# A change to a kernel

A Trainium2 kernel in Tile. Each change is traced through the code before it is run; then its result is given, and at the end why.

## The inputs

From the reference program:

~~~python
D_MODEL = 1024
BATCH = 1
SEQ = 1024
DEPTH = 1
N_META = 16
HGRN_HEAD_V = 128
HGRN_WIDTH = D_MODEL // 2
HGRN_HEADS = HGRN_WIDTH // HGRN_HEAD_V
HGRN_EXPAND = 128
HGRN_KDIM = HGRN_HEADS * HGRN_EXPAND
CHUNK = 64
POOL_WINDOWS = (2, 4, 8, 16)
POOL_GROUPS = len(POOL_WINDOWS)
POOL_WIDTH = D_MODEL // 2
POOL_GROUP_DIM = POOL_WIDTH // POOL_GROUPS
D_FF = 2816
CONV_WIDTH = 3
EPS = 1e-6
LOG_FLOOR = 1e-30
SPLITS = (HGRN_KDIM, HGRN_KDIM, HGRN_WIDTH, HGRN_WIDTH, POOL_WIDTH, D_MODEL, D_MODEL)
IN_COLS = sum(SPLITS)
kernel_name = "hybrid_hgrn2_pool_convffn_trunk"
_drawn_inputs = setup_inputs
def setup_inputs(seed: int = 0) -> dict:
    key = jax.random.key(seed)
    ks = jax.random.split(key, 24)
    nrm = lambda k, shape, s: jax.random.normal(k, shape, jnp.float32) * s
    gain = lambda k, shape: 1.0 + nrm(k, shape, 0.05)
    return {
        "x": nrm(ks[0], (BATCH, SEQ, D_MODEL), 1.0),
        "meta_tokens": nrm(ks[1], (N_META, D_MODEL), 1.0),
        "mix_norm_pre": gain(ks[2], (DEPTH, D_MODEL)),
        "mix_norm_post": gain(ks[3], (DEPTH, D_MODEL)),
        "w_in": nrm(ks[4], (DEPTH, D_MODEL, IN_COLS), D_MODEL ** -0.5),
        "hgrn_lower_bounds": nrm(ks[5], (DEPTH, HGRN_KDIM), 0.5),
        "hgrn_out_norm": gain(ks[6], (DEPTH, HGRN_WIDTH)),
        "w_branch_hgrn": nrm(ks[7], (DEPTH, HGRN_WIDTH, D_MODEL), HGRN_WIDTH ** -0.5),
        "pool_proj": nrm(ks[8], (DEPTH, POOL_GROUPS, POOL_GROUP_DIM, POOL_GROUP_DIM), POOL_GROUP_DIM ** -0.5),
        "pool_scale": gain(ks[9], (DEPTH, POOL_WIDTH)),
        "w_branch_pool": nrm(ks[10], (DEPTH, POOL_WIDTH, D_MODEL), POOL_WIDTH ** -0.5),
        "w_out": nrm(ks[11], (DEPTH, D_MODEL, D_MODEL), D_MODEL ** -0.5),
        "ffn_norm_pre": gain(ks[12], (DEPTH, D_MODEL)),
        "ffn_norm_post": gain(ks[13], (DEPTH, D_MODEL)),
        "ffn_w_gate": nrm(ks[14], (DEPTH, D_MODEL, D_FF), D_MODEL ** -0.5),
        "ffn_w_up": nrm(ks[15], (DEPTH, D_MODEL, D_FF), D_MODEL ** -0.5),
        "ffn_conv_w": nrm(ks[16], (DEPTH, CONV_WIDTH, D_FF), CONV_WIDTH ** -0.5),
        "ffn_conv_b": nrm(ks[17], (DEPTH, D_FF), 0.02),
        "ffn_w_down": nrm(ks[18], (DEPTH, D_FF, D_MODEL), D_FF ** -0.5),
    }
def setup_inputs(seed=0):
    import zlib
    import numpy as np
    out = dict(_drawn_inputs(seed))
    spreads = {}
    factors = {'ffn_conv_b': 4.908}
    for name, (base, spread) in spreads.items():
        noise = np.random.default_rng([zlib.crc32(name.encode()), seed]).standard_normal(out[name].shape)
        drawn = base * np.exp(spread * noise) if base else spread * noise
        out[name] = __import__('jax').numpy.asarray(drawn.astype(out[name].dtype))
    for name, factor in factors.items():
        out[name] = (out[name] * factor).astype(out[name].dtype)
    return out
~~~

## The kernel

This version passes the check below. Parts that the changes do not touch are left out, as marked.

~~~python
from contextlib import ExitStack
import concourse.bass as bass
import concourse.tile as tile
from concourse import mybir
from concourse.masks import make_identity
from concourse._compat import with_exitstack
F32 = mybir.dt.float32
F32R = mybir.dt.float32r
U8 = mybir.dt.uint8
AF = mybir.ActivationFunctionType
ALU = mybir.AluOpType
P = 128
D = 1024
SEQ = 1024
NM = 16
L = SEQ + NM
KD = D // P
HALO = 2
T0 = NM - HALO
TQ = L - T0
CW = TQ // 3
HEADS = 4
B = 32
NCH = 8
FF = 2816
KF = FF // P
POOL_WINDOWS = (2, 4, 8, 16)
EPS = 1e-6
LOG_FLOOR = 1e-30
LSPLIT = 2.0 ** -60
LUP = 2.0 ** 60
KT = 6
HT = 514
EARLY = 4
EARLY_G = 2
SUMS_AT = {5: (2,), 6: (2, 1), 8: (3,), 9: (1, 3), 10: (1, 4), 11: (4, 0), 12: (0, 0)}
FM_SLOTS = 24
NRAW = 3
ZA = 4
AHEAD = 3
ORDER = ("F0 c0 Q0 h0 F1 h0 c1 Q1 h0 h1 F2 h1 c2 h0 Q2 h1 h2 G2 h0 h1 h2 h0 F3 h0 h2 c3 PV0 h1 h2 h1 Q3 h3 h1 "
         "h3 h1 PV1 h3 sp0 PV2 h2 h3 sa1 sp1 sp2 PP0 h2 PV3 h2 h3 sp3 PP1 h0 G3 h3 PP2 h3 PP3 BB0 h2 BB1 BB2 "
         "sa2 BB3 h3 BB4 BB5 sa0 sa3 BA0 BA1 BB6 BA2 BB7 BA3 BA4 BA5 BA6 BA7")
POOLED = ("e1k.0 e1k.3 kdmul.2 kdmul.3 kdsub.2 lk32.1 lk4.1 lk64.0 lq16.1 lq16.3 lq32.0 lq32.1 lq32.2 lq4.0 "
          "lq64.0 lq64.3 lq8.0 lq8.1 lq8.2 osg.2 qsmul.2 qsmul.3 sub2.2 sub32.1 sub4.1 sub8.1 sub8.3 wBA2 wBA6 "
          "wBA7 wBB2 wF0 wF2 wF3 wPP2 wPV0 wPV1 wPV2 wPV3 wQ0 wQ1 wQ3").split()
TRUNC = False
CH_ALL = [(0, 348), (348, 346), (694, 346)]
CH_Q = [(0, CW), (CW, CW), (2 * CW, CW)]
@with_exitstack
def trunk_kernel(ctx: ExitStack, tc: tile.TileContext, x, meta_tokens, mix_norm_pre,
                 mix_norm_post, w_in, hgrn_lower_bounds, hgrn_out_norm, w_branch_hgrn,
                 pool_proj, pool_scale, w_branch_pool, w_out, ffn_norm_pre, ffn_norm_post,
                 ffn_w_gate, ffn_w_up, ffn_conv_w, ffn_conv_b, ffn_w_down, out):
    nc = tc.nc
    act, dve, pool_e, pe = nc.scalar, nc.vector, nc.gpsimd, nc.tensor
    cnt = [0]
    const = ctx.enter_context(tc.tile_pool(name="const", bufs=1))
    upool = ctx.enter_context(tc.tile_pool(name="upool", bufs=2))
    wst = ctx.enter_context(tc.tile_pool(name="wst", bufs=3))
    sm = ctx.enter_context(tc.tile_pool(name="sm", bufs=4))
    PSUM = bass.MemoryType.PSUM
    stage = {}
    def open_pool(key, bufs, space=bass.MemoryType.SB):
        stage[key] = ExitStack()
        cnt[0] += 1
        stage[key, "p"] = stage[key].enter_context(
            tc.tile_pool(name=f"{key}{cnt[0]}", bufs=bufs, space=space, reuse_waits="tile"))
    def close_pool(*keys):
        for key in keys:
            stage[key].close()
    dram = ctx.enter_context(tc.tile_pool(name="dram", bufs=1, space=bass.MemoryType.DRAM))
    def nm(s):
        cnt[0] += 1
        return f"{s}_{cnt[0]}"
    def slot(n, dtype=F32, name="s"):
        return stage["fm", "p"].tile([P, n], dtype, tag="fm", name=nm(name), padded_shape=[P, L])
    def ubig(dtype, name, n=KD * L):
        return upool.tile([P, n], dtype, tag="u", name=nm(name), padded_shape=[P, KD * L])
    def bank(name="ps"):
        return stage["ps", "p"].tile([P, 512], F32, tag="ps", name=nm(name))
    def pair(name):
        return stage["pf", "p"].tile([P, 1024], F32, tag="pf", name=nm(name))
    def pair_banks(name="pt"):
        t = pair(name)
        return t[:, :512], t[:, 512:]
    def wraw_tile():
        return wst.tile([P, 1024], F32, tag="wraw", name=nm("wraw"), bufs=NRAW)
    def small(shape, name, tag, bufs=4):
        return sm.tile(shape, F32, tag=tag, name=nm(name), bufs=bufs)
    def rr(a):
        return a.bitcast(F32)
    open_pool("fm", FM_SLOTS)
    open_pool("ps", 8, PSUM)
    eps_t = const.tile([P, 1], F32, name="eps_t")
    dve.memset(eps_t, EPS)
    act.activation(small([P, 1], "std", "ns"), eps_t, AF.Sqrt)
    ident = const.tile([P, P], F32, name="ident")
    make_identity(nc, ident)
    onesm = const.tile([P, P], F32, name="onesm")
    pool_e.memset(onesm, 1.0 / P)
    def gain_bc(src, name):
        t = slot(D, name=name)
        nc.sync.dma_start(t, src[0].partition_broadcast(P))
        return t
    def wsplit(src, n_k, n_c, eng=dve):
        raw = wst.tile([P, n_k * n_c], F32, tag="wraw", name=nm("wraw"), bufs=NRAW, padded_shape=[P, 1024])
        nc.sync.dma_start(raw.rearrange("p (k c) -> p k c", k=n_k), src)
        hi = wst.tile([P, n_k * n_c], F32R, tag="whi", name=nm("whi"), padded_shape=[P, 1024])
        lo = wst.tile([P, n_k * n_c], F32R, tag="wlo", name=nm("wlo"), padded_shape=[P, 1024])
        act.copy(hi, raw)
        eng.tensor_tensor(lo, raw, rr(hi), ALU.subtract)
        return (hi.rearrange("p (k c) -> p k c", k=n_k), lo.rearrange("p (k c) -> p k c", k=n_k))
    class Loader:
        def __init__(self, srcs, get=wsplit):
            self.srcs, self.get, self.got, self.at = srcs, get, [], 0
            self.ahead()
        def ahead(self):
            while len(self.got) < min(len(self.srcs), self.at + AHEAD):
                self.got.append(self.get(*self.srcs[len(self.got)]))
        def next(self):
            self.at += 1
            return self.got[self.at - 1]
    def wblock(w, k0, n_k, c0, n_c):
        return w[k0 * P : (k0 + n_k) * P, c0 : c0 + n_c].rearrange("(k p) c -> p k c", p=P)
    def mm3(ps, a, b, first, last):
        (ahi, alo), (bhi, blo) = a, b
        pe.matmul(ps, ahi, bhi, start=first, stop=False)
        pe.matmul(ps, ahi, blo, start=False, stop=False)
        pe.matmul(ps, alo, bhi, start=False, stop=last)
    def proj(w, col, n_k, xs, chunks, ws=None, name="pj"):
        if ws is None:
            ws = wsplit(wblock(w, 0, n_k, col, P), n_k, P)
        whi, wlo = ws
        banks = [bank(name) for _ in chunks]
        for k in range(n_k):
            for (lo, n), ps in zip(chunks, banks):
                xhi, xlo = xs(k, lo, n)
                pe.matmul(ps[:, :n], whi[:, k, :], xhi, start=(k == 0), stop=False)
                pe.matmul(ps[:, :n], whi[:, k, :], xlo, start=False, stop=False)
            for (lo, n), ps in zip(chunks, banks):
                xhi, _ = xs(k, lo, n)
                pe.matmul(ps[:, :n], wlo[:, k, :], xhi, start=False, stop=(k == n_k - 1))
        return banks
    class Strassen:
        ORDER = ("P1", "P2", "P6", "P5", "P3", "P7", "P4")
        MOVING = dict(P1="b11", P2="b21", P3="b22", P4="t4", P5="t1", P6="t2", P7="t3")
        def __init__(self, units, run, early, quarters, span, put, whole):
            self.units, self.run, self.early, self.bq = units, run, early, quarters
            self.span, self.put, self.whole = span, put, whole
            self.raws, self.sums, self.p1s, self.halves = {}, {}, {}, {}
            self.seq = []
            for e in range(0, early, 2):
                self.seq += [(e, "P1"), (e + 1, "P1"), (e, "P2"), (e + 1, "P2")]
            for u in run:
                self.seq += [(u, p) for p in self.ORDER if u >= early or p not in ("P1", "P2")]
            self.got, self.at, self.prompt = [], 0, []
        def ahead(self, n):
            while len(self.got) < min(len(self.seq), self.at + n):
                i = len(self.got)
                if i % 2 == 0:
                    self.hi = wst.tile([P, 1024], F32R, tag="whi", name=nm("whi"))
                    self.lo = wst.tile([P, 1024], F32R, tag="wlo", name=nm("wlo"))
                hi, lo = (t[:, (i % 2) * 512 : (i % 2) * 512 + 512].rearrange("p (k c) -> p k c", k=4)
                          for t in (self.hi, self.lo))
                src = self.operand(*self.seq[i])
                act.copy(hi, src)
                (pool_e if 4 <= i < 2 * self.early else dve).tensor_tensor(lo, src, rr(hi), ALU.subtract)
                self.got.append((hi, lo))
        def load_first(self, u):
            w, c = self.units[u]
            t = wraw_tile()
            nc.sync.dma_start(t.rearrange("p (k c) -> p k c", k=KD), wblock(w, 0, KD, c, P))
            v = t.rearrange("p (k c) -> p k c", k=KD)
            self.raws[u, "first"] = (v[:, :4], v[:, 4:])
        def load_unit(self, u):
            if (u, "raw") in self.raws:
                return
            w, c = self.units[u]
            ab = []
            for h in range(2):
                t = wraw_tile()
                v = t.rearrange("p (k c) -> p k c", k=4)
                self.loaded = nc.sync.dma_start(v, wblock(w, 4 * h, 4, c, 2 * P))
                ab.append(v)
            a11, a21, a12, a22 = ab[0][:, :, :P], ab[0][:, :, P:], ab[1][:, :, :P], ab[1][:, :, P:]
            self.raws[u, "raw"] = (a11, a12, a22)
            sa, sb = slot(1024, name="swa"), slot(1024, name="swb")
            s1, s2, s3, s4 = (t[:, i * 512 : (i + 1) * 512].rearrange("p (k c) -> p k c", k=4)
                              for t in (sa, sb) for i in range(2))
            pool_e.tensor_tensor(s1, a21, a22, ALU.add)
            pool_e.tensor_tensor(s2, s1, a11, ALU.subtract)
            pool_e.tensor_tensor(s3, a11, a21, ALU.subtract)
            pool_e.tensor_tensor(s4, a12, s2, ALU.subtract)
            self.sums[u] = (s1, s2, s3, s4)
        def operand(self, u, p):
            if (u, "first") in self.raws and p in ("P1", "P2"):
                return self.raws[u, "first"][p == "P2"]
            if p in ("P1", "P2", "P4"):
                return self.raws[u, "raw"][("P1", "P2", "P4").index(p)]
            return self.sums[u][("P5", "P6", "P7", "P3").index(p)]
        def product(self, u, p, then=None):
            assert self.seq[self.at] == (u, p)
            x = pair(p)
            self.at += 1
            whi, wlo = self.got[self.at - 1]
            q = self.MOVING[p]
            c0, o0, n = self.span(u)
            cuts = [(c0, o0, 512 - o0), (c0 + 512 - o0, 512, n - 512 + o0)][: 1 + (n + o0 > 512)]
            for k in range(4):
                xh, xl = (self.bq[q + h][k * len(self.bq[q + h]) // 4] for h in "hl")
                kk = k % xh.shape[1]
                xh, xl = xh[:, kk, :], xl[:, kk, :]
                for c, o, w in cuts:
                    pe.matmul(x[:, o : o + w], whi[:, k, :], xh[:, c : c + w], start=(k == 0), stop=False)
                    pe.matmul(x[:, o : o + w], whi[:, k, :], xl[:, c : c + w], start=False, stop=False)
                for c, o, w in cuts:
                    pe.matmul(x[:, o : o + w], wlo[:, k, :], xh[:, c : c + w], start=False, stop=(k == 3))
            x = x[:, o0 : o0 + n]
            if then and self.prompt:
                then(x)
                self.ahead(self.prompt.pop(0) - self.at)
                return x
            self.ahead(4)
            if then:
                then(x)
            return x
        def half(self, key, i, n, name):
            if key not in self.halves:
                self.halves[key] = slot(2 * HT, name=name)
            return self.halves[key][:, i * HT : i * HT + n]
        def begin(self):
            self.load_first(0)
            self.load_first(1)
            self.ahead(4)
            self.load_first(2)
            self.load_first(3)
        def first(self, u):
            n = self.span(u)[2]
            key = (("e", u // 2), u % 2) if u < self.early else (("u", u), 0)
            self.p1s[u] = self.half(*key, n, "p1")
            return (lambda: self.product(u, "P1", lambda x: act.copy(self.p1s[u], x)),
                    lambda: self.product(u, "P2", lambda x: self.put(u, 0, 0, self.p1s[u], x)))
        def start_pair(self, e):
            p = [self.first(e + i) for i in range(2)]
            if e + 2 >= self.early:
                self.load_unit(self.run[0])
            return p
        def rest(self, u):
            u2 = self.p1s[u]
            dve.tensor_tensor(u2, u2, self.product(u, "P6"), ALU.add)
            x5 = self.product(u, "P5")
            self.put(u, 0, 1, u2, x5, self.product(u, "P3"))
            self.whole(u, 0)
            dve.tensor_tensor(u2, u2, self.product(u, "P7"), ALU.add)
            self.put(u, 1, 1, u2, x5)
            self.put(u, 1, 0, u2, self.product(u, "P4"))
            self.whole(u, 1)
        def finish(self):
            for i, u in enumerate(self.run):
                if i + 1 < len(self.run):
                    self.load_unit(self.run[i + 1])
                if u >= self.early:
                    for f in self.first(u):
                        f()
                self.rest(u)
    def halves_tmp(n):
        t = slot(8 * n, name=nm("tt"))
        return [t[:, i * 4 * n : (i + 1) * 4 * n].rearrange("p (k t) -> p k t", k=4) for i in range(2)]
    def parts(q, d, bq):
        n = 4 // len(bq[q])
        return [(slice(i * n, (i + 1) * n), t[:, :, d]) for i, t in enumerate(bq[q])]
    def put(q, src, d, eng, bq=None):
        for (ks, hi), (_, lo) in zip(parts(q + "h", d, bq or fq), parts(q + "l", d, bq or fq)):
            act.copy(hi, src[:, ks])
            eng.tensor_tensor(lo, src[:, ks], rr(hi), ALU.subtract)
    def row_rstd(ssq, rows, tag):
        std = small([P, 1], "std", tag + "s")
        act.activation(std[:rows], ssq[:rows], AF.Sqrt, bias=eps_t[:rows], scale=1.0 / D)
        rstd = small([P, 1], "rstd", tag + "r")
        dve.reciprocal(rstd[:rows], std[:rows])
        return rstd
    def norm_steps(row, rows, gbc):
        ssq = small([P, 1], "ssq", "nq")
        un = slot(D, name="un")
        act.activation(un[:rows], row[:rows], AF.Square, accum_out=ssq[:rows])
        rstd = row_rstd(ssq, rows, "n")
        yield un
        for j in range(2):
            n = slice(j * 512, (j + 1) * 512)
            dve.scalar_tensor_tensor(un[:rows, n], row[:rows, n], rstd[:rows], gbc[:rows, n], ALU.mult, ALU.mult)
            yield un
    def norm_rows(row, rows, gbc):
        return list(norm_steps(row, rows, gbc))[-1]
    def feature_steps(un, rows, uhi, ulo, t_at, more=None):
        for j in range(2):
            pt = bank("pt")
# ... lines 298 to 308 left out
    def to_features(*args):
        for _ in feature_steps(*args):
            pass
# ... lines 312 to 314 left out
    WIN = w_in[0]
    CQ, CF, CI, CG, CV, CA, CB = 0, 512, 1024, 1536, 2048, 2560, 3584
    row_tiles = [(0, NM)] + [(NM + P * i, P) for i in range(NCH)]
    def load_row(t0, rows):
        row = slot(D, name="row")
        src = meta_tokens[:, :] if t0 == 0 else x[0, t0 - NM : t0 - NM + rows, :]
        nc.sync.dma_start(row[:rows], src)
        return row
    def load_wi(j):
        raw = slot(1024, name="wiraw")
        nc.sync.dma_start(raw.rearrange("p (k c) -> p k c", k=2), wblock(WIN, 2 * j, 2, CI, 512))
        return raw
# ... lines 327 to 333 left out
    NPR = 4 * KF + 3 * HEADS
    for at, n, src in ((0, 3 * KF, ffn_conv_w[0].rearrange("j (f p) -> (j f) p", p=P)),
                       (3 * KF, KF, ffn_conv_b[0].rearrange("(f p) -> f p", p=P)),
                       (4 * KF, HEADS, hgrn_lower_bounds[0].rearrange("(h p) -> h p", p=P)),
                       (4 * KF + HEADS, HEADS, hgrn_out_norm[0].rearrange("(h p) -> h p", p=P)),
                       (4 * KF + 2 * HEADS, HEADS, pool_scale[0].rearrange("(h p) -> h p", p=P))):
        nc.sync.dma_start(prow[at : at + n], src)
    par = const.tile([P, NPR], F32, name="par")
    cvw = par[:, : 3 * KF].rearrange("p (j f) -> p j f", j=3)
    cvb = par[:, 3 * KF : 4 * KF]
    lbt, ong, psc = (par[:, 4 * KF + i * HEADS : 4 * KF + (i + 1) * HEADS] for i in range(3))
    lb = const.tile([P, HEADS], F32, name="lb")
    oml = const.tile([P, HEADS], F32, name="oml")
    def params():
        pt = bank("pp")
        pe.transpose(pt[:, :NPR], prow[:NPR], ident[:NPR, :NPR])
        dve.tensor_copy(par, pt[:, :NPR])
        gam = const.tile([P, HEADS], F32, name="gam")
        gsum = const.tile([P, HEADS], F32, name="gsum")
        dve.tensor_tensor(gam, lbt, lbt, ALU.subtract)
        act.activation(gam, gam, AF.Exp)
        dve.reciprocal(gsum, gam)
        dve.tensor_tensor(gam, gam, gsum, ALU.mult)
        dve.tensor_tensor(lb, gam, gam, ALU.subtract)
        dve.tensor_scalar(lb, lb, 0.0, 1.0, ALU.max, ALU.min)
        dve.tensor_scalar(oml, lb, -1.0, 1.0, ALU.mult, ALU.add)
    again = const.tile([P, L], U8, name="again")
    pool_e.memset(again, 1)
    pool_e.memset(again[:, 0:1], 0)
    pool_e.memset(again[:, NM:].rearrange("p (c t) -> p c t", c=NCH)[:, :, 0:1], 0)
    ones1 = slot(P, name="ones1")
    dve.memset(ones1[:1], 1.0)
    g1 = slot(D, name="g1")
    junk_bank = bank("pj")
    def warm(n):
        for _ in range(n):
            pe.matmul(junk_bank[:, :P], onesm, ident, start=True, stop=True)
    warm(2)
    gps = [bank("pg1") for _ in range(2)]
    for j in range(2):
        pe.matmul(gps[j], ones1[:1], g1row[:1, j * 512 : (j + 1) * 512], start=True, stop=True)
    wi = []
    def split_wi(raw):
        if len(wi) < 3:
            hi, lo = (wst.tile([P, 1024], F32R, tag=t, name=nm(t)) for t in ("whi", "wlo"))
        else:
            hi, lo = slot(1024, F32R, "wihi"), slot(1024, F32R, "wilo")
        act.copy(hi, raw)
        dve.tensor_tensor(lo, raw, rr(hi), ALU.subtract)
        wi.append((hi, lo))
    def v_mm(ps, t0, k):
        hi, lo = wi[k // 2]
        c = slice((k % 2) * 512, (k % 2) * 512 + 512)
        mm3(ps[:, :], (uhi[:, k, t0 : t0 + P], ulo[:, k, t0 : t0 + P]), (hi[:, c], lo[:, c]), k == 0, k == KD - 1)
    def v_out(ps, t0):
        if t0 == 0:
            act.copy(vmeta[:NM], ps[:NM, :])
        else:
            v = slot(512, name="v")
            act.copy(v, ps)
            nc.sync.dma_start(vd[(t0 - NM) // P], v)
    uns = {}
    def v_norm(i):
        if i < len(vtiles):
            uns[i] = norm_rows(rows_in[i], vtiles[i][1], g1)
    t12 = {}
    def sums_of(t0):
        a = slice(t0 - 512, t0 - 512 + P)
        t1, t2 = t12[a.start] = halves_tmp(P)
        def more(j, src):
            if j == 0:
                dve.tensor_tensor(t1, src, rr(uhi[:, :4, a]), ALU.subtract)
                dve.tensor_tensor(t1, t1, rr(ulo[:, :4, a]), ALU.subtract)
            else:
                dve.tensor_tensor(t2, src, t1, ALU.subtract)
        return more
    def v_feat(i):
        if i < len(vtiles):
            t0, rows = vtiles[i]
            to_features(uns[i], rows, uhi, ulo, t0, sums_of(t0) if t0 >= NM + 5 * P else None)
    vd = dram.tile([NCH, P, 512], F32, name="vscr")
    vmeta = const.tile([P, 512], F32, name="vmeta")
    LEVELS = (2, 4, 8, 16)
    masks = {}
    mbase = const.tile([P, B], U8, name="mbase")
    mtmps = slot(P + len(LEVELS) * P // 2, name="mtmps")
    mtmp = mtmps[:, :P]
    def own_blocks(dst, src, n):
        for i in range(P // B):
            r = slice(i * B, (i + 1) * B)
            pool_e.tensor_copy(dst[r], src[r, i * n : (i + 1) * n])
    pool_e.memset(mtmp, 1.0)
    pool_e.affine_select(out=mtmp, in_=mtmp, compare_op=ALU.is_ge, fill=0.0, base=0,
                         pattern=[[-2, P // 2], [0, 2]], channel_multiplier=1)
    pool_e.affine_select(out=mtmp, in_=mtmp, compare_op=ALU.is_ge, fill=0.0, base=0,
                         pattern=[[2, P // 2], [1, 2]], channel_multiplier=-1)
    own_blocks(mbase, mtmp, B)
    for i, h in enumerate(LEVELS):
        mt = mtmps[:, P + i * P // 2 : P + (i + 1) * P // 2]
        pool_e.memset(mt, 1.0)
        pool_e.affine_select(out=mt, in_=mt, compare_op=ALU.is_ge, fill=0.0, base=0,
                             pattern=[[-2 * h, P // (2 * h)], [0, h]], channel_multiplier=1)
        pool_e.affine_select(out=mt, in_=mt, compare_op=ALU.is_ge, fill=0.0, base=h - 1,
                             pattern=[[2 * h, P // (2 * h)], [0, h]], channel_multiplier=-1)
        masks[h] = const.tile([P, B // 2], U8, name=f"mask{h}")
        own_blocks(masks[h], mt, B // 2)
    def V(c, h):
        return heads[h]["v"][:, c * P : (c + 1) * P]
    def u_all(k, lo, n):
        return uhi[:, k, lo : lo + n], ulo[:, k, lo : lo + n]
    def u_q(k, lo, n):
        return uhi[:, k, T0 + lo : T0 + lo + n], ulo[:, k, T0 + lo : T0 + lo + n]
    def blocks(t, lo, h):
        return t[:, lo:L].rearrange("p (b two h) -> p b two h", two=2, h=h)
    heads = [dict() for _ in range(HEADS)]
    def eng(op):
        return pool_e if op in POOLED else dve
    sgs = {}
    def post_f(h, pf):
        kk, b, f, f2 = slot(L, name="kk"), slot(L, name="b"), slot(L, name="f"), slot(L, name="f2")
        for (lo, n), ps in zip(CH_ALL, pf):
            act.activation(f[:, lo : lo + n], ps[:, :n], AF.Sigmoid)
            act.activation(kk[:, lo : lo + n], ps[:, :n], AF.Sigmoid, scale=-1.0)
        return lambda: chain_f(h, kk, b, f, f2)
    def chain_f(h, kk, b, f, f2):
        dve.tensor_scalar(f, f, oml[:, h : h + 1], lb[:, h : h + 1], ALU.mult, ALU.add)
        dve.tensor_scalar(f2, f, LOG_FLOOR, LSPLIT, ALU.max, ALU.min)
        dve.tensor_scalar(f, f, LSPLIT, None, ALU.max)
        act.activation(f2, f2, AF.Ln, scale=LUP)
        act.activation(f, f, AF.Ln)
        eng(f"lf.{h}").tensor_tensor(f, f, f2, ALU.add)
        dve.tensor_tensor_scan(b, again, f, 0.0, ALU.mult, ALU.add)
        heads[h].update(kk=kk, b=b, f=f)
    def post_q(h, pq):
        q = slot(L, name="q")
        for (lo, n), ps in zip(CH_ALL, pq):
            act.activation(q[:, lo : lo + n], ps[:, :n], AF.Copy, scale=oml[:, h : h + 1])
        heads[h]["q"] = q
    def head_steps(h):
        q, kk, b, lf = (heads[h][z] for z in ("q", "kk", "b", "f"))
        heads[h]["v"] = slot(NCH * P, name="vh")
        nc.sync.dma_start(heads[h]["v"].rearrange("p (c v) -> p c v", c=NCH),
                          vd[:, :, h * P : (h + 1) * P].rearrange("c p v -> p c v"))
        sc = slot(NCH * P, name="sc")
        scm = small([NM, NM], "scm", "scm", 2)
        pool_e.memset(sc, 0.0)
        near = small([P, NCH * B], "near", "near", 2)
        pool_e.memset(near, 0.0)
        pool_e.memset(scm, 0.0)
        def level_in(lv):
            lo = 0 if 2 * lv <= NM else NM
            nb = (L - lo) // (2 * lv)
            d = slot(L, name="d")
# ... lines 487 to 495 left out
        def level_mm(lv, qk):
            ps = bank("sl")
            half = lv >= B
            for c in range(NCH):
                t = NM + c * P
                if half:
                    for i in range(P // (2 * lv)):
                        s, n = t + 2 * lv * i, 2 * lv * i
# ... lines 504 to 506 left out
                for i in range(P // B):
                    own = qk[:, t + i * B : t + (i + 1) * B]
                    rhs = own.rearrange("p (b two h) -> p b two h", two=2, h=lv)[:, :, 1, :]
                    pe.matmul(ps[i * B : (i + 1) * B, c * B // 2 : (c + 1) * B // 2], own, rhs, start=True, stop=True)
            pm = None
            if 2 * lv <= NM:
                pm = bank("sm")
# ... lines 514 to 516 left out
        def level_out(lv, ps, pm):
            if lv >= B:
                o3 = sc.rearrange("p (c t) -> p c t", c=NCH)
                p3 = ps[:, : NCH * lv].rearrange("p (c h) -> p c h", c=NCH)
                for i in range(P // (2 * lv)):
                    n = 2 * lv * i
                    dve.tensor_copy(o3[n : n + lv, :, n + lv : n + 2 * lv], p3[n : n + lv])
                return
            n = B // 2
            dve.copy_predicated(near.rearrange("p (c b two h) -> p c b two h", c=NCH, two=2, h=lv)[:, :, :, 1, :],
                                masks[lv].rearrange("p (o b h) -> p o b h", o=1, h=lv).to_broadcast([P, NCH, n // lv, lv]),
                                ps[:, : NCH * n].rearrange("p (c b h) -> p c b h", c=NCH, h=lv))
            if pm is not None:
                dve.copy_predicated(scm.rearrange("p (b two h) -> p b two h", two=2, h=lv)[:, :, 1, :],
                                    masks[lv][:NM, : NM // 2].rearrange("p (b h) -> p b h", h=lv),
# ... lines 532 to 540 left out
        act.activation(qs, b, AF.Exp)
        for t0, n, w in ((0, 1, NM), (NM, NCH, P)):
            bc = b[:, t0 : t0 + n * w].rearrange("p (c t) -> p c t", t=w)
            kc = kd[:, t0 : t0 + n * w].rearrange("p (c t) -> p c t", t=w)
            eng(f"kdsub.{h}").tensor_tensor(kc, bc[:, :, w - 1 : w].to_broadcast([P, n, w]), bc, ALU.subtract)
        act.activation(kd, kd, AF.Exp)
        ebl = small([P, NCH], "ebl", "ebl", 2)
        act.activation(ebl.rearrange("p (c t) -> p c t", t=1),
                       b[:, NM:L].rearrange("p (c t) -> p c t", t=P)[:, :, P - 1 : P], AF.Exp)
# ... lines 550 to 628 left out
    sgd = dram.tile([EARLY_G, P, TQ], F32, name="gscr")
    def post_g(h, pg):
        sg = slot(TQ, name="sg")
        for (lo, n), ps in zip(CH_Q, pg):
            act.activation(sg[:, lo : lo + n], ps[:, :n], AF.Sigmoid)
        if h < EARLY_G:
            nc.sync.dma_start(sgd[h], sg)
        else:
            sgs[h] = sg
# ... lines 638 to 646 left out
        bufs = [s1, s2]
# ... lines 648 to 654 left out
    def pool_split(g):
        w = POOL_WINDOWS[g]
        cur, vp = pooled[g]
        if w > T0 + 1:
            c1 = small([P, 1], "c1", "c1", 2)
            dve.tensor_reduce(c1, vp[:, 0 : T0 + 1], mybir.AxisListType.X, ALU.add)
            dve.tensor_scalar(cur[:, T0 : T0 + 1], c1, float(w) / (T0 + 1), None, ALU.mult)
        dve.scalar_tensor_tensor(cur[:, T0:L], cur[:, T0:L], 1.0 / w, vp[:, T0:L], ALU.mult, ALU.subtract)
        pin[g] = split(cur[:, T0:L], "pl")
    def split(src, name):
        hi, lo_ = slot(TQ, F32R, name + "h"), slot(TQ, F32R, name + "l")
        act.copy(hi, src)
        dve.tensor_tensor(lo_, src, rr(hi), ALU.subtract)
        return hi, lo_
    def post_pp(g, pp):
        a, b_ = slot(TQ, F32R, "phi"), slot(TQ, F32R, "plo")
        for (lo, n), ps in zip(CH_Q, pp):
            act.activation(a[:, lo : lo + n], ps[:, :n], AF.Copy, scale=psc[:, g : g + 1])
            dve.scalar_tensor_tensor(b_[:, lo : lo + n], ps[:, :n], psc[:, g : g + 1], rr(a[:, lo : lo + n]),
                                     ALU.mult, ALU.subtract)
        phi[g], plo[g] = a, b_
    sas, sbs, z = {}, {}, {}
    sd = dram.tile([2 * KD, P, TQ], F32, name="sscr")
    def put_gate(u, i, h, a, b, c=None):
        g = slot(HT, name="sg")
        dve.tensor_tensor(g, a, b, ALU.add)
        if c is not None:
            dve.tensor_tensor(g, g, c, ALU.add)
        act.activation(g, g, AF.Sigmoid)
        if h == 0:
            nc.sync.dma_start(sd[2 * u + i, :, :HT], g)
        else:
            nc.sync.dma_start(sd[2 * u + i, :, HT:], g[:, HALO:])
    def load_gate(d, b, m):
        d[m] = slot(TQ, name="sa")
        nc.sync.dma_start(d[m], sd[b * KD + m])
    def post_branch(d, m, qa):
        for (lo, n), ps in zip(CH_Q, qa):
            dve.tensor_tensor(d[m][:, lo : lo + n], d[m][:, lo : lo + n], ps[:, :n], ALU.mult)
    ahl = {}
    def a_x(k, lo, n):
        return ahl[k][0][:, lo : lo + n], ahl[k][1][:, lo : lo + n]
    def p_x(k, lo, n):
        return phi[k][:, lo : lo + n], plo[k][:, lo : lo + n]
# ... lines 699 to 721 left out
    def two_halves(q):
        for h in "hl":
            gq[q + h] = [slot(2 * HT, F32R, q + h).rearrange("p (k t) -> p k t", k=2) for _ in range(2)]
# ... lines 725 to 752 left out
    E = mybir.EngineType
# ... lines 754 to 838 left out
    def split_z(c, k):
        zc = slot(2 * CW, F32R, "zc")
        zh, zl = zc[:, :CW], zc[:, CW:]
        act.copy(zh, z[k][:, c * CW : (c + 1) * CW])
        dve.tensor_tensor(zl, z[k][:, c * CW : (c + 1) * CW], rr(zh), ALU.subtract)
        return zh, zl
    z0 = []
    gens, after = {}, {}
# ... lines 847 to 869 left out
        after[kind, i] = post(banks)
# ... lines 871 to 876 left out
    hs = dram.tile([TQ, D], F32, name="hscr")
    close_pool("ps")
    open_pool("pf", 4, PSUM)
    Q = 4 * HT
    v1, v2 = ubig(F32R, "v1", 4 * Q), ubig(F32R, "v2", 4 * Q)
    fq = {}
# ... lines 883 to 885 left out
    def add_quarters(*names):
        for q in names:
            for h in "hl":
                fq[q + h] = [slot(2 * HT, F32R, q + h).rearrange("p (k t) -> p k t", k=2) for _ in range(2)]
    g2 = gain_bc(mix_norm_post, "g2")
    g3 = gain_bc(ffn_norm_pre, "g3")
    RT = CW // 3
    wlos = [dram.tile([P, D], F32, name=f"wlos{k}") for k in range(KD)]
    def wo_parts(c, k):
        if c == 0:
            hi, lo = wsplit(wblock(w_out[0], k, 1, 0, D), 1, D, pool_e)
            pool_e.dma_start(wlos[k], rr(lo[:, 0]))
            return hi, lo
        raw = wraw_tile()
        nc.sync.dma_start(raw, w_out[0][k * P : (k + 1) * P])
        hi, lo = (wst.tile([P, D], F32R, tag=t, name=nm(t)) for t in ("whi", "wlo"))
        nc.sync.dma_start(rr(lo), wlos[k])
        act.copy(hi, raw)
        return [t.rearrange("p (k c) -> p k c", k=1) for t in (hi, lo)]
    wo = Loader([(c, k) for c in range(3) for k in range(KD)], wo_parts)
    def by_rows(move):
        for r in (slice(0, RT - HALO), slice(RT - HALO, RT)):
            move(r)
    def load_res(t0):
        row = slot(D, name="row2")
        if t0 == 0:
            nc.sync.dma_start(row[:HALO], meta_tokens[T0:NM, :])
            nc.sync.dma_start(row[HALO:RT], x[0, 0 : RT - HALO, :])
        else:
            by_rows(lambda r: nc.sync.dma_start(row[r], x[0, t0 - HALO + r.start : t0 - HALO + r.stop, :]))
        return row
    def t_tmp(n, name):
        return slot(n, name=nm(name))
    def to_quarters(un, t_at, banks):
# ... lines 920 to 925 left out
        if n1:
            for src, q in zip(srcs, ("b11", "b21")):
                put(q, src[:, :, :n1], slice(t_at, t_at + n1), dve)
        f = max(0, HT - HALO - t_at)
        n2 = RT - f
# ... lines 931 to 939 left out
        dve.tensor_tensor(t2, c22, t1, ALU.subtract)
        put("t2", t2, d, dve)
        dve.tensor_tensor(c12, c22, c12, ALU.subtract)
        put("t1", t1, d, dve)
        put("b22", c22, d, pool_e)
        put("t3", c12, d, dve)
        negdiff(t2, t2, "b21", d)
        return lambda: put("t4", t2, d, pool_e)
    def combine(eng, dst, src, op, q, d):
        for h in "hl":
            for ks, t in parts(q + h, d, fq):
                eng.tensor_tensor(dst[:, ks], src[:, ks], rr(t), op)
            src = dst
    def negdiff(dst, src, q, d):
        pool_e.tensor_tensor(dst, rr(fq[q + "h"][0][:, :, d]), src, ALU.subtract)
        pool_e.tensor_tensor(dst, rr(fq[q + "l"][0][:, :, d]), dst, ALU.add)
    rows, z_at = {}, {}
    def next_z(n):
        for i in range(len(z_at), min(len(z_at) + n, 3 * KD)):
            z_at[i] = split_z(i // KD, i % KD)
    def mix_tile(c, k, w, x_, i):
        (whi, wlo), (zh, zl) = w, z_at[c * KD + k]
        t = slice(i * RT, (i + 1) * RT)
        for j in range(2):
            n = slice(j * 512, (j + 1) * 512)
            mm3(x_[:RT, n], (zh[:, t], zl[:, t]), (whi[:, 0, n], wlo[:, 0, n]), k == 0, k == KD - 1)
    class Rows:
        def __init__(self, c, tiles_):
            self.t0 = [c * CW + i * RT for i in range(3)]
            self.x, self.m, self.un, self.ssq = tiles_, [], [], []
        def take(self, i):
            m1, ssq = slot(D, name="m1"), small([P, 1], "ssq2", "mq", 6)
            junk = t_tmp(D, "junk")
            act.activation(junk[:RT], self.x[i][:RT], AF.Square, accum_out=ssq[:RT])
            dve.tensor_tensor(m1[:RT], self.x[i][:RT], g2[:RT], ALU.mult)
            self.m.append(m1)
            self.ssq.append(ssq)
        def add(self, i):
            m1, t0 = self.m[i], self.t0[i]
            rstd = row_rstd(self.ssq[i], RT, "m")
            dve.scalar_tensor_tensor(m1[:RT], m1[:RT], rstd[:RT], rows.pop(t0)[:RT], ALU.mult, ALU.add)
            by_rows(lambda r: nc.sync.dma_start(hs[t0 + r.start : t0 + r.stop, :], m1[r]))
        def norm(self, i):
            m1, ssq, un = self.m[i], small([P, 1], "ssq", "nq"), slot(D, name="un")
            act.activation(un[:RT], m1[:RT], AF.Square, accum_out=ssq[:RT])
            rstd = row_rstd(ssq, RT, "n")
            dve.scalar_tensor_tensor(un[:RT], m1[:RT], rstd[:RT], g3[:RT], ALU.mult, ALU.mult)
            self.un.append(un)
        def feat(self, i):
            return to_quarters(self.un[i], self.t0[i], pair_banks()) or (lambda: None)
    def load_rows(c):
        rows.update({c * CW + i * RT: load_res(c * CW + i * RT) for i in range(3)})
    WD = ffn_w_down[0]
    KH = KF // 2
    ysum = [dram.tile([P, 7, 512], F32, name=f"ysum{k}") for k in range(KH)]
    wsum = [dram.tile([P, 4, 512], F32, name=f"wsum{k}") for k in range(KH)]
    def store_y(m):
        y, k = ya_[m], m % KH
        s3 = slot(512, name="ys")
        pool_e.tensor_tensor(s3, y[:, 0], y[:, 1], ALU.add)
        if m < KH:
            nc.sync.dma_start(ysum[k][:, 0:2], y)
            nc.sync.dma_start(ysum[k][:, 3:6], s3.rearrange("p (o t) -> p o t", o=1).to_broadcast([P, 3, 512]))
        else:
            nc.sync.dma_start(ysum[k][:, 6], y[:, 0])
            nc.sync.dma_start(ysum[k][:, 2], y[:, 1])
            pool_e.dma_start(ysum[k][:, 1:4:2], y[:, 1:2].to_broadcast([P, 2, 512]), accum_op=ALU.add)
            pool_e.dma_start(ysum[k][:, 5], s3, accum_op=ALU.add)
    def sum_w(k):
        up_, dn = (WD[(KH * j + k) * P : (KH * j + k + 1) * P].rearrange("p (j c) -> p j c", j=2) for j in range(2))
        with tc.issue_after(ffn.loaded.ins):
            nc.sync.dma_start(wsum[k][:, 0:2], up_)
            nc.sync.dma_start(wsum[k][:, 2:4], dn)
        for n, (d, src) in enumerate(((0, up_[:, 1]), (1, dn[:, 1]), (3, wsum[k][:, 0]), (2, wsum[k][:, 3]))):
            later.append((tick[0] + (1, 1, 2, 3)[n], wsum[k][:, d], src))
    later, tick = [], [0]
    def add_later(all_=False):
        tick[0] += 1
        for e in [e for e in later if all_ or e[0] <= tick[0]]:
            later.remove(e)
            pool_e.dma_start(e[1], e[2], accum_op=ALU.add)
    UNITS = ([(j, 0) for j in range(EARLY)] + [(j, 1) for j in range(EARLY)]
             + [(j, up) for j in range(EARLY, KF // 2) for up in range(2)])
    RUN = [u for e in range(EARLY) for u in (e, e + EARLY)] + list(range(2 * EARLY, len(UNITS)))
    def span(up):
        return (2, 0, HT - 2) if up else (0, 254, HT)
    gs, ya_ = {}, {}
    def gate_tile(m):
        if m not in gs:
            gs[m] = slot(2 * HT, name="g").rearrange("p (h t) -> p h t", h=2)
        return gs[m]
    def conv(m):
        if m not in ya_:
            ya_[m] = slot(SEQ, name="y").rearrange("p (h t) -> p h t", h=2)
        g, a = gs[m], ya_[m]
        n = HT - HALO
        dve.tensor_scalar(a, g[:, :, 2 : 2 + n], cvw[:, 2, m : m + 1], cvb[:, m : m + 1], ALU.mult, ALU.add)
        for j in (1, 0):
            dve.scalar_tensor_tensor(a, g[:, :, j : j + n], cvw[:, j, m : m + 1], a, ALU.mult, ALU.add)
        act.activation(a, a, AF.Gelu_apprx_tanh)
    def put_ffn(u, i, h, a, b, c=None):
        j, up = UNITS[u]
        m = 2 * j + i
        d = ffn.half(("u", u), 1, HT - HALO, "w") if up else gate_tile(m)[:, h]
        dve.tensor_tensor(d, a, b, ALU.add)
        if c is not None:
            dve.tensor_tensor(d, d, c, ALU.add)
        if up and m < KH:
            dve.scalar_tensor_tensor(ya_[m][:, h], d, -1.0, ya_[m][:, h], ALU.mult, ALU.mult)
        elif up:
            dve.tensor_tensor(ya_[m][:, h], ya_[m][:, h], d, ALU.mult)
    def whole_ffn(u, i):
        j, up = UNITS[u]
        m = 2 * j + i
        add_later()
        if up:
            store_y(m)
        elif i == 0:
            sum_w(j)
        if not up:
            conv(m)
        if u == len(UNITS) - 2 and i == 1:
            for k in range(3):
                load_ops(0, k)
        if u == len(UNITS) - 1 and i == 0:
            preps[0] = prep(0, 0)
    ffn = Strassen([((ffn_w_up if up else ffn_w_gate)[0], 2 * j * P) for j, up in UNITS], RUN, EARLY, fq,
                   lambda u: span(UNITS[u][1]), put_ffn, whole_ffn)
    big, loads, preps, rot = [], {}, {}, [0]
    def next_rot():
        rot[0] += 1
        return rot[0] % 2
    def load_ops(s_, k):
        if (s_, k) in loads:
            return
        up_, dn = (WD[(KH * j + k) * P : (KH * j + k + 1) * P] for j in range(2))
        lft, rgt = slice(0, 512), slice(512, 1024)
        if s_ == 3:
            t = loads[s_, k] = wst.tile([P, 1024], F32, tag="wlo", name=nm("yw"))
            nc.sync.dma_start(t[:, lft], ysum[k][:, 6])
            nc.sync.dma_start(t[:, rgt], dn[:, lft])
            return
        if s_ == 0 and k < 3:
            y, w = slot(1024, name="yt"), wraw_tile() if k == 0 else slot(1024, name="wd")
        else:
            y, w = wst.tile([P, 1024], F32, tag="whi", name=nm("yt")), wraw_tile()
        e = 2 * s_
        nc.sync.dma_start(y, ysum[k][:, e : e + 2].rearrange("p e c -> p (e c)"))
        if s_ == 1:
            nc.sync.dma_start(w, wsum[k][:, 2:4].rearrange("p e c -> p (e c)"))
        else:
            nc.sync.dma_start(w[:, rgt if s_ == 0 else lft], wsum[k][:, s_ // 2])
            nc.sync.dma_start(w[:, lft if s_ == 0 else rgt], up_[:, lft] if s_ == 0 else dn[:, rgt])
        loads[s_, k] = (y, w)
    def cut(hi, lo, src):
        act.copy(hi, src)
        dve.tensor_tensor(lo, src, rr(hi), ALU.subtract)
    def prep(s_, k):
        if not big:
            big.append(ubig(F32, "acc", 8 * SEQ).rearrange("p (k c) -> p k c", k=8))
            big.append(ubig(F32R, "rot", 8 * SEQ).rearrange("p (k c) -> p k c", k=8))
        load_ops(s_, k)
        y, w = loads.pop((s_, k))
        i = next_rot()
        yh, yl, wh, wl = (big[1][:, 2 * j + i, :] for j in range(4))
        cut(wh, wl, w)
        cut(yh, yl, y)
        return [((yh[:, h], yl[:, h]), (wh[:, h], wl[:, h])) for h in (slice(0, 512), slice(512, 1024))]
    z_at.update(enumerate(z0))
    last, t4s = None, []
    load_rows(0)
    with tc.manual_schedule(engines={E.PE, E.Activation, E.DVE, E.Pool}):
        for c in range(3):
            tiles_ = [pair("pm") for _ in range(3)]
            own = Rows(c, tiles_)
            for k in range(KD if c < 2 else KD - 3):
                w = wo.next()
                for i in range(3):
# ... lines 1118 to 1122 left out
                next_z(1)
                if k == 0 and c > 0:
                    load_rows(c)
                if last:
                    if k < 2:
                        last.norm(k + 1)
                    if k in (2, 3, 4):
                        if c == 2 and k == 3:
                            add_quarters("t2", "t3", "t4")
                        t4s.append(last.feat(k - 2))
                    if k > 4 and t4s:
                        t4s.pop(0)()
            if c < 2:
# ... lines 1136 to 1139 left out
                last = own
        ffn.load_first(0)
        ffn.load_first(1)
        ffn.load_first(2)
        ws = [wo.next() for _ in range(3)]
        for i in range(3):
            for k in range(KD - 3, KD):
                mix_tile(2, k, ws[k - KD + 3], tiles_[i], i)
            own.take(i)
            if i == 0:
                own.add(0)
                t4s.pop(0)
                t4s.pop(0)()
            if i == 1:
                ffn.ahead(2)
                own.norm(0)
                own.add(1)
        ffn.ahead(4)
        ffn.load_first(3)
        ffn.prompt = [5, 6, 8, 8, 8, 10, 10, 11]
        p = [ffn.first(e) for e in range(EARLY)]
        p[0][0]()
        own.norm(1)
        own.add(2)
        p[1][0]()
        own.norm(2)
        p[0][1]()
        ffn.load_unit(RUN[0])
        t4s.append(own.feat(0))
        p[1][1]()
        t4s.append(own.feat(1))
        p[2][0]()
        p[3][0]()
        t4s.append(own.feat(2))
        p[2][1]()
        p[3][1]()
        for f in t4s:
            f()
    with tc.manual_schedule(engines={E.Pool}):
        ffn.finish()
        add_later(True)
    close_pool("pf")
    open_pool("ps", 8, PSUM)
    g4 = gain_bc(ffn_norm_post, "g4")
    ssq4 = const.tile([P, 2, NCH], F32, name="ssq4")
    NT = NCH // 2
    def acc(i):
        return [big[0][:, 2 * i + t // 2, (t % 2) * 512 : (t % 2) * 512 + 512] for t in range(NT)]
    u2, c21, c12, c11 = (acc(i) for i in range(4))
    c22 = u2
    def multiply(banks, ops, first, last, tiles=range(NT)):
        (yh, yl), (wh, wl) = ops
        for t in tiles:
            tt = slice(t * P, (t + 1) * P)
            mm3(banks[t], (yh[:, tt], yl[:, tt]), (wh, wl), first, last)
    def prep_last(k, hold):
        load_ops(3, k)
        if hold:
            hi, lo = slot(1024, F32R, "yh"), slot(1024, F32R, "yl")
        else:
            i = next_rot()
            hi, lo = big[1][:, i, :], big[1][:, 2 + i, :]
        cut(hi, lo, loads.pop((3, k)))
        held[k] = (hi[:, :512], lo[:, :512]), (hi[:, 512:], lo[:, 512:])
    items = [(s_, k) for s_ in range(3) for k in range(KH)]
    held = {}
    def ahead(at):
        for i in range(at, min(at + 3, len(items))):
            load_ops(*items[i])
        if at < len(items):
            preps[at] = prep(*items[at])
    hrow = {}
    def load_h(t):
        hrow[t] = slot(D, name="hrow")
        nc.sync.dma_start(hrow[t], hs[HALO + t * P : HALO + (t + 1) * P, :])
    def half_norm(src, t, j):
        act.activation(junk, src, AF.Square, accum_out=ssq4[:, j, t : t + 1])
        dve.tensor_tensor(src, src, g4[:, j * 512 : (j + 1) * 512], ALU.mult)
        if j == 1:
            dve.tensor_scalar(ssq4[:, 1, t : t + 1], ssq4[:, 1, t : t + 1], 1.0 / D, EPS, ALU.mult, ALU.add)
    def finish(t, left, right):
        std = small([P, 1], "std", "fstd")
        act.activation(std, ssq4[:, 0, t : t + 1], AF.Sqrt, bias=ssq4[:, 1, t : t + 1], scale=1.0 / D)
        rstd = small([P, 1], "rstd", "frstd")
        dve.reciprocal(rstd, std)
        row = hrow[t]
        for j, src in enumerate((left, right)):
            n = slice(j * 512, (j + 1) * 512)
            dve.scalar_tensor_tensor(row[:, n], src, rstd, row[:, n], ALU.mult, ALU.add)
            nc.sync.dma_start(out[0, t * P : (t + 1) * P, n], row[:, n])
    early = [(k, True) for k in list(range(KT, KH - 2)) + list(range(KT))]
    ahead(1)
    for s_ in range(3):
        banks = [[bank("pd") for _ in range(NT)] for _ in range(2)]
        for k in range(KH):
# ... lines 1235 to 1237 left out
            ahead(at + 2)
            if at >= 3 and early and at % 3 == 0:
                load_ops(3, early[0][0])
            if at >= 3 and early and at % 3 == 1:
                prep_last(*early.pop(0))
            if s_ == 2 and k in (KH - 6, KH - 4):
                for t in ((0, 1) if k == KH - 6 else (2, 3)):
                    load_h(NT + t)
            if s_ == 2 and k == KH - 3:
                load_ops(3, KH - 2)
                load_ops(3, KH - 1)
        pa, pb = banks
        for t in range(NT):
# ... lines 1251 to 1253 left out
            elif s_ == 1:
                dve.tensor_tensor(u2[t], pb[t], c11[t], ALU.subtract)
                dve.tensor_tensor(c21[t], pa[t], u2[t], ALU.subtract)
                pool_e.tensor_tensor(c12[t], c12[t], u2[t], ALU.subtract)
            else:
                dve.scalar_tensor_tensor(c22[t], c12[t], -1.0, pa[t], ALU.mult, ALU.subtract)
                dve.tensor_tensor(c21[t], c21[t], pa[t], ALU.add)
# ... lines 1261 to 1283 left out
_INS = ["x", "meta_tokens", "mix_norm_pre", "mix_norm_post", "w_in", "hgrn_lower_bounds", "hgrn_out_norm",
        "w_branch_hgrn", "pool_proj", "pool_scale", "w_branch_pool", "w_out", "ffn_norm_pre", "ffn_norm_post",
        "ffn_w_gate", "ffn_w_up", "ffn_conv_w", "ffn_conv_b", "ffn_w_down"]
_OUTS = [((1, SEQ, D), "float32")]
def kernel(**inputs):
# ... lines 1289 to 1295 left out
    for name in _INS:
        a = _np.ascontiguousarray(inputs[name])
        arrays[f"in_{name}_dram"] = a
        args.append(nc.dram_tensor(f"in_{name}_dram", a.shape, _mybir.dt.from_np(a.dtype), kind="ExternalInput").ap())
    for i, (shape, dtype) in enumerate(_OUTS):
        dt = _mybir.dt.from_np(_np.dtype(dtype))
        args.append(nc.dram_tensor(f"out_{i}_dram", shape, dt, kind="ExternalOutput").ap())
# ... lines 1303 to 1308 left out
~~~

## The check

Each version is built for the chip and then run in the instruction-level simulator with its race detector on. The run must end, and the outputs must be finite and agree with the reference within bounds. A version can fail by a data race, a semaphore race, a deadlock, NaN or inf, wrong values, a read of memory that it has not written, or a refusal by the build. The simulator fills memory that was never written with NaN and refuses most reads of bytes that still belong to an earlier tile. Tile gives a tile its slot at its first write; tiles of one tag take their slots in the order in which the code first writes them, while other ready work may be reordered; a deadlock over slots is found when the kernel is built. The race detector takes semaphore waits and drains, with what follows from them, as order. Queue order serves between TensorE's matmuls and transposes, except in the row-tile case below; on another engine it does not order a compute instruction's write after an earlier compute instruction's read, whatever the distance. It also counts as data races, when nothing orders them, two engines on one PSUM bank and 32-partition quadrant, reads included; two matmuls from different row tiles of one tiling mode into one bank and quadrant; and two Pool instructions in which different Q7 cores both read or both write the same 16 partitions, the cores being counted from each operand's start partition. A wait on an engine's compute instruction covers its earlier compute instructions. Most reads of SBUF or PSUM bytes last written under another tensor's name are refused, padding included.

## Change 1, to the kernel above

~~~diff
--- before.py
+++ after.py
@@ -32,6 +32,7 @@
 KT = 6
 HT = 514
 EARLY = 4
+EARLY_F = 6
 EARLY_G = 2
 SUMS_AT = {5: (2,), 6: (2, 1), 8: (3,), 9: (1, 3), 10: (1, 4), 11: (4, 0), 12: (0, 0)}
 FM_SLOTS = 24
@@ -357,10 +358,6 @@
         dve.tensor_tensor(lb, gam, gam, ALU.subtract)
         dve.tensor_scalar(lb, lb, 0.0, 1.0, ALU.max, ALU.min)
         dve.tensor_scalar(oml, lb, -1.0, 1.0, ALU.mult, ALU.add)
-    again = const.tile([P, L], U8, name="again")
-    pool_e.memset(again, 1)
-    pool_e.memset(again[:, 0:1], 0)
-    pool_e.memset(again[:, NM:].rearrange("p (c t) -> p c t", c=NCH)[:, :, 0:1], 0)
     ones1 = slot(P, name="ones1")
     dve.memset(ones1[:1], 1.0)
     g1 = slot(D, name="g1")
@@ -437,6 +434,10 @@
                              pattern=[[2 * h, P // (2 * h)], [0, h]], channel_multiplier=-1)
         masks[h] = const.tile([P, B // 2], U8, name=f"mask{h}")
         own_blocks(masks[h], mt, B // 2)
+    again = const.tile([P, L], U8, name="again")
+    pool_e.memset(again, 1)
+    pool_e.memset(again[:, 0:1], 0)
+    pool_e.memset(again[:, NM:].rearrange("p (c t) -> p c t", c=NCH)[:, :, 0:1], 0)
     def V(c, h):
         return heads[h]["v"][:, c * P : (c + 1) * P]
     def u_all(k, lo, n):
@@ -1018,9 +1019,9 @@
         for e in [e for e in later if all_ or e[0] <= tick[0]]:
             later.remove(e)
             pool_e.dma_start(e[1], e[2], accum_op=ALU.add)
-    UNITS = ([(j, 0) for j in range(EARLY)] + [(j, 1) for j in range(EARLY)]
-             + [(j, up) for j in range(EARLY, KF // 2) for up in range(2)])
-    RUN = [u for e in range(EARLY) for u in (e, e + EARLY)] + list(range(2 * EARLY, len(UNITS)))
+    UNITS = ([(j, 0) for j in range(EARLY_F)] + [(j, 1) for j in range(EARLY_F)]
+             + [(j, up) for j in range(EARLY_F, KF // 2) for up in range(2)])
+    RUN = [u for e in range(EARLY_F) for u in (e, e + EARLY_F)] + list(range(2 * EARLY_F, len(UNITS)))
     def span(up):
         return (2, 0, HT - 2) if up else (0, 254, HT)
     gs, ya_ = {}, {}
@@ -1063,7 +1064,7 @@
                 load_ops(0, k)
         if u == len(UNITS) - 1 and i == 0:
             preps[0] = prep(0, 0)
-    ffn = Strassen([((ffn_w_up if up else ffn_w_gate)[0], 2 * j * P) for j, up in UNITS], RUN, EARLY, fq,
+    ffn = Strassen([((ffn_w_up if up else ffn_w_gate)[0], 2 * j * P) for j, up in UNITS], RUN, EARLY_F, fq,
                    lambda u: span(UNITS[u][1]), put_ffn, whole_ffn)
     big, loads, preps, rot = [], {}, {}, [0]
     def next_rot():
@@ -1156,15 +1157,16 @@
                 own.add(1)
         ffn.ahead(4)
         ffn.load_first(3)
-        ffn.prompt = [5, 6, 8, 8, 8, 10, 10, 11]
-        p = [ffn.first(e) for e in range(EARLY)]
+        ffn.prompt = [5, 6, 8, 8, 8, 10, 10, 12, 13, 14, 15, 15]
+        p = [ffn.first(e) for e in range(EARLY_F)]
         p[0][0]()
         own.norm(1)
         own.add(2)
         p[1][0]()
         own.norm(2)
         p[0][1]()
-        ffn.load_unit(RUN[0])
+        ffn.load_first(4)
+        ffn.load_first(5)
         t4s.append(own.feat(0))
         p[1][1]()
         t4s.append(own.feat(1))
@@ -1173,6 +1175,11 @@
         t4s.append(own.feat(2))
         p[2][1]()
         p[3][1]()
+        ffn.load_unit(RUN[0])
+        p[4][0]()
+        p[5][0]()
+        p[4][1]()
+        p[5][1]()
         for f in t4s:
             f()
     with tc.manual_schedule(engines={E.Pool}):
~~~

### Trace

1. The hunks, in order.
 - `EARLY_F = 6` is a new constant; `EARLY` stays 4.
 - `again` (const, U8 `[P, L]`) and its three Pool memsets move behind the mask building.
 - `UNITS` and `RUN` use 6, and so does the `Strassen` argument `early`. This touches `seq`, the "fm" tag (`p1` halves, `g` tiles) and the Pool/DVE choice in `ahead`.
 - `ffn.prompt` grows to 12 entries and `p` to 6 units.
 - `load_unit(RUN[0])` moves from after `p[0][1]()` to after `p[3][1]()`. `load_first(4)` and `load_first(5)` take its old place (tag "wraw").
 - Four products are added ahead of `for f in t4s: f()`.

2. `again`: is it written before it is read? The only printed reader is `dve.tensor_tensor_scan(b, again, f, ...)` in `chain_f`, traced later. The name is bound before `chain_f` is called, and Tile orders the read behind the memsets. Only the Pool issue order changes, so this closes.

3. Unit lists. KF = 22, so KF // 2 = 11.
 - `UNITS` has 6 + 6 + 5·2 = 22 entries.
 - `RUN` is 0, 6, 1, 7, 2, 8, 3, 9, 4, 10, 5, 11, then 12..21, each unit once.
 - Gate unit j precedes up unit j + 6, so `gs` and `ya_` exist when `put_ffn` multiplies.
 - `whole_ffn` tests `len(UNITS) - 2` and `- 1`, which are units 20 = (10, 0) and 21 = (10, 1), as before.

4. Does the assert in `product` hold? `seq` starts (0,P1) (1,P1) (0,P2) (1,P2) (2,P1) (3,P1) (2,P2) (3,P2) (4,P1) (5,P1) (4,P2) (5,P2), then (0,P6) (0,P5) (0,P3) (0,P7) (0,P4). The calls `p[0][0]`, `p[1][0]`, `p[0][1]`, `p[1][1]`, then 2, 3, 2, 3, then 4, 5, 4, 5 agree with it entry by entry.

5. Are the operands present when `ahead` asks for them? The prompt value is the total of `got`.
 - Product 3 brings 8.
 - Product 6 brings 10, so indices 8 and 9 need `raws[4, "first"]` and `raws[5, "first"]`, loaded after product 3.
 - Product 8 brings 12, the two P2 operands.
 - Product 9 brings 13, which is (0,P6), and needs `sums[0]`; `load_unit` ran just before it.
 - Products 10 and 11 bring 14 and 15. No KeyError arises.

6. Tag "wraw", 3 slots.
 - Raw 0, 1 and 2 fill them.
 - Raw 3 follows raw 0 (free after index 2), raw 4 follows raw 1 (index 3), raw 5 follows raw 2 (index 6).
 - `load_unit(0)` takes raw 3's slot (index 7) and raw 4's (index 10). Indices 6 and 7 are split at product 3, index 10 at product 8, both earlier in code than the load. The tag closes without a cycle.

7. Tag "fm", 24 slots: does the longer early phase fit? The deciding block is inside `tc.manual_schedule(engines={E.PE, E.Activation, E.DVE, E.Pool})`, so these four engines keep code order there. The tiles live at `load_unit(RUN[0])`, after `p[3][1]()`:
 - `add_quarters("t2", "t3", "t4")`: 3 names, h and l, 2 tiles each, gives 12 slots, all needed by later products. Each is already written: the c = 1 features and the `t4s.pop(0)()` at i == 0 have run.
 - `p1` halves: `("e", 0)` and `("e", 1)`, kept for `rest`: 2.
 - `gate_tile` for m = 0, 2, 4, 6, written by the four P2 products and kept for `conv`: 4.

8. Which temporaries are still held? `to_quarters` ends with `return lambda: put("t4", t2, d, pool_e)`, so its `t2` is last read when the lambda runs. Its allocation line is among those partly left out, but the printed helpers that give such float temporaries, `halves_tmp` and `t_tmp`, both call `slot`, which is tag "fm".
 - The c = 1 tiles start at 342, 456 and 570. The first gives n2 = 114 − 170 < 0, consistent with its bare `t4s.pop(0)`. The second is run at i == 0. The third stays pending, because the loop for c = 2 stops at k = 4 and `if k > 4 and t4s` never fires.
 - `own.feat(0)`, `feat(1)` and `feat(2)` add three more.
 - Nothing between `own.take(0)` and the end of the block runs a lambda except the final `for f in t4s: f()`. So 4 slots are held.

 The sum is 12 + 2 + 4 + 4 = 22.

9. `load_unit(0)` then writes `swa` and `swb` on Pool: 24 of 24. The version before the change reaches the same 12 + 2 + 4 + 4 + 2 = 24 just before its `t4s` loop. That agrees with `FM_SLOTS = 24` and supports the one-slot-per-lambda reading.

10. The next call is `p[4][0]()`. `first(4)` made its half under key `("e", 2)`, a new tile. Its first write is `act.copy(self.p1s[u], x)`, which asks for a 25th slot. What could free one?
 - `swa` needs the splits of indices 12 and 13. With `prompt` non-empty, `product` calls `then(x)` before `self.ahead(...)`, so `act.copy(hi, src)` for index 12 is behind the blocked copy on ACT.
 - `swb` needs (0,P3) and (0,P7), later still.
 - The four `t2` temporaries need `put("t4", ...)`, which begins with `act.copy(hi, src[:, ks])` and is behind the copy in ACT's code order.
 - `gs` tiles wait for `conv`, in `finish`; the `("e", ...)` halves and the quarters are needed there as well.

 Each release depends on an ACT instruction behind the one that waits. ACT is held to code order here, so ready work cannot be pulled ahead. The slots form a cycle, on every schedule the block allows.

11. Had the copy got through, the new P2 products would ask for `gs[8]` and `gs[10]` ahead of the same loop: 27 in all.

12. Remaining places.
 - The lo splits for indices 4 to 11 now go to Pool; these are SBUF operands, F32 and F32R, as indices 4 to 7 already were.
 - In `finish`, 12 + 3 + 6 = 21 long-lived slots plus the sums would also be tight, but that comes later.
 - PSUM tag "pf" holds 4 pairs; the added products use the same copy-and-release pattern.

13. Weighing. The moved memsets, the operand order and "wraw" all close. The "fm" cycle at the first write of the third `("e", ...)` half is met while the kernel is built, ahead of any simulated access. The one weak link is the unseen allocation of `t2`, backed by the exact fit at 24. The forecast is a deadlock over slots.

Verdict before the run: it deadlocks (chance of passing: 6 in 100).

### Result

The version deadlocked.

~~~text
DeadlockException: Deadlock detected!
Tile p1_1018_7477 (needed by I-7869, InstTensorCopy from kernel.py::243) is waiting for a slot of tag 'fm' of pool 'fm1' (bufs=24); all of that tag's slots are held by g_1034_7584, g_1045_7652, g_1061_7799, g_1063_7826, p1_1016_7475, p1_1017_7476, swa_1068_7838, swb_1069_7839, t2h_963_7258, t2h_964_7259, t2l_965_7260, t2l_966_7261, t3h_967_7262, t3h_968_7263, t3l_969_7264, t3l_970_7265, t4h_971_7266, t4h_972_7267, t4l_973_7268, t4l_974_7269, tt_1040_1041_7605, tt_1047_1048_7663, tt_1056_1057_7752, tt_984_985_7338.
Tile wraw_1098_8153 (needed by I-8154, InstDMACopy from kernel.py::185) is waiting for a slot of tag 'wraw' of pool 'wst' (bufs=3); all of that tag's slots are held by wraw_1067_7836, wraw_1080_7979, wraw_1081_7981.
If the tiles on a line above must be live at the same time, raise bufs= for their tag or give some of them another tag.
  line 1310, in kernel: with _tile.TileContext(nc, schedule_with_timeline_sim=True) as tc:
~~~

## Trying a fix

Step 10 found this: p1_1018_7477 is the third early half, blocked at the `act.copy`. The list confirms step 8: four tt tiles among 24 holders. The loop `for f in t4s: f()` must precede `p[4][0]()`. The "wraw" line names a later load, blocked downstream.

~~~diff
--- before.py
+++ after.py
@@ -1176,4 +1176,6 @@
         p[2][1]()
         p[3][1]()
+        for f in t4s:
+            f()
         ffn.load_unit(RUN[0])
         p[4][0]()
@@ -1181,6 +1183,4 @@
         p[4][1]()
         p[5][1]()
-        for f in t4s:
-            f()
     with tc.manual_schedule(engines={E.Pool}):
         ffn.finish()
~~~

The four tt tiles go first: 18 slots, 20 with the sums, 23 with the third half, `gs[8]` and `gs[10]`. Splits 12 and 13 release `swa`. In `finish`, unit 6's half meets 12 + 3 + 5 + 2 y + 2 sums = 24 and must wait for unit 1's splits to free `swa`. Those need only unit 6's first three products, in three of four PSUM pairs. Without manual order on ACT and DVE this closes, without slack. Chance of passing: 72 in 100.

The patched version passed the check.

The run confirms that running the lambdas early closes both reported waits and that `finish` fits; the patched version was not run on a chip. It cures the fault, keeps all six early units, and gives up `put("t4", ...)` behind the four added products. "The loop `for f in t4s: f()` must precede `p[4][0]()`" is too strong: by count, two of the four lambdas there suffice (not run). The try's "23" counts `swa` as still held: split 13 frees it before `gs[8]` is written, so the count there peaks at 22.

## Why change 1 failed

A tile takes its slot at its first write, and a cycle over slots is found at build, as the check's text says. Before the change no third half was opened ahead of the lambdas, and product 6 also split (0,P6) and (0,P5), which freed `swa`: 12 + 2 + 4 + 4 + 1 = 23 of 24.

On a chip. The build stops while the instructions are being ordered, so no program exists and nothing reaches a chip.

The trace in hindsight. Steps 8 to 10 decided it. Step 11 is false in "27 in all": product 10 brings index 13, so `swa` would be free before product 11 writes `g[8]`, and the peak is 26 (not run), two slots over and not three. Step 9 is false in saying that the version before the change reaches the same 24: there `swa` is free before the last two `g` tiles are written, so the exact fit that steps 9 and 13 lean on is not there. Step 8 rested on the left-out part of `to_quarters`; the four `tt` names in the message settle that. Step 8 is false in saying that nothing but the final loop runs a lambda after `own.take(0)`: the `t4s.pop(0)()` at i == 0 comes after it. The step had already counted that lambda as run, so its four held slots stand.

To carry over. When a change adds first writes to a tag or moves them, add up the tiles of that tag live at each one, those kept for deferred lambdas included. Where the slots are full, check that some release does not wait for that write, for example through an engine's fixed order or through data.
